# A change to a kernel

A Trainium2 kernel in raw Bass. Each change is traced through the code before it is run; then its result is given, and at the end why.

## The inputs

From the reference program:

~~~python
D_MODEL = 1024
BATCH = 1
SEQ = 512
DEPTH = 1
DEC_BATCH = 8
DEC_SEQ = 4
PAST_LEN = 2048
PAGE_SIZE = 128
H_A = 8
NOPE_DIM = 64
ROPE_DIM = 32
V_DIM = 64
Q_LORA = 768
KV_LORA = 256
MLA_THETA = 10000.0
H_B = 8
HD_B = 64
ROT_B = HD_B // 4
ROPE_THETA = 500000.0
DILATIONS = ((128, 1), (512, 4), (2048, 16))
WIN_MAX = 2048
BAND_BLOCK = 128
Q_BLOCK = 128
D_FF = -(-8 * D_MODEL // (3 * 256)) * 256
PLE_DIM = 256
EPS = 1e-6
NEG_INF = -1e30
B_WIDTH = H_B * HD_B
_A_END = Q_LORA + KV_LORA + ROPE_DIM
SPLIT_POINTS = (Q_LORA, Q_LORA + KV_LORA, _A_END, _A_END + B_WIDTH, _A_END + 2 * B_WIDTH)
IN_WIDTH = _A_END + 3 * B_WIDTH
MIX_WIDTH = H_A * V_DIM + H_B * HD_B
kernel_name = 'hybrid_mla_dilated_swa_decoder_step'
_drawn_inputs = setup_inputs
def setup_inputs(seed: int = 0) -> dict:
    key = jax.random.key(seed)
    keys = list(jax.random.split(key, 40))
    f32 = jnp.float32
    def nrm(shape, scale=1.0):
        return jax.random.normal(keys.pop(), shape, f32) * scale
    def gain(n):
        return 1.0 + 0.05 * jax.random.normal(keys.pop(), (DEPTH, n), f32)
    def dense(i, o):
        return nrm((DEPTH, i, o), i ** -0.5)
    n_pages = PAST_LEN // PAGE_SIZE
    n_used = DEC_BATCH * n_pages
    n_pool = n_used + max(1, n_used // 4)
    win_buf = min(WIN_MAX, PAST_LEN)
    page_table = jax.random.permutation(keys.pop(), n_pool)[:n_used].reshape(DEC_BATCH, n_pages).astype(jnp.int32)
    return {
        'x_prompt': nrm((BATCH, SEQ, D_MODEL)),
        'x_sample': nrm((DEC_BATCH, DEC_SEQ, D_MODEL)),
        'cache_latent': nrm((DEPTH, n_pool, PAGE_SIZE, KV_LORA)),
        'cache_krope': nrm((DEPTH, n_pool, PAGE_SIZE, ROPE_DIM)),
        'cache_swa_k': nrm((DEPTH, DEC_BATCH, win_buf, H_B, HD_B)),
        'cache_swa_v': nrm((DEPTH, DEC_BATCH, win_buf, H_B, HD_B)),
        'page_table': page_table,
        'p_prompt': nrm((DEPTH, BATCH, SEQ, PLE_DIM)),
        'p_sample': nrm((DEPTH, DEC_BATCH, DEC_SEQ, PLE_DIM)),
        'g_attn': gain(D_MODEL),
        'w_in': dense(D_MODEL, IN_WIDTH),
        'g_qa': gain(Q_LORA),
        'w_qb': dense(Q_LORA, H_A * (NOPE_DIM + ROPE_DIM)),
        'g_kva': gain(KV_LORA),
        'w_kvb': dense(KV_LORA, H_A * (NOPE_DIM + V_DIM)),
        'g_qn': gain(NOPE_DIM),
        'g_qr': gain(ROPE_DIM),
        'g_kn': gain(NOPE_DIM),
        'g_kr': gain(ROPE_DIM),
        'g_qs': gain(HD_B),
        'g_ks': gain(HD_B),
        'g_oa': gain(H_A * V_DIM),
        'g_ob': gain(B_WIDTH),
        'w_o': dense(MIX_WIDTH, D_MODEL),
        'g_ffn': gain(D_MODEL),
        'w_gate': dense(D_MODEL, D_FF),
        'w_up': dense(D_MODEL, D_FF),
        'w_down': dense(D_FF, D_MODEL),
        'g_ple': gain(D_MODEL),
        'w_ple_gate': dense(D_MODEL, D_MODEL),
        'b_ple_gate': nrm((DEPTH, D_MODEL), 0.02),
        'w_ple_proj': dense(PLE_DIM, D_MODEL),
    }
def setup_inputs(seed=0):
    import zlib
    import numpy as np
    out = dict(_drawn_inputs(seed))
    spreads = {}
    factors = {'g_qr': 5.034, 'g_kn': 2.971, 'g_ple': 8.0, 'b_ple_gate': 52.78}
    for name, (base, spread) in spreads.items():
        noise = np.random.default_rng([zlib.crc32(name.encode()), seed]).standard_normal(out[name].shape)
        drawn = base * np.exp(spread * noise) if base else spread * noise
        out[name] = __import__('jax').numpy.asarray(drawn.astype(out[name].dtype))
    for name, factor in factors.items():
        out[name] = (out[name] * factor).astype(out[name].dtype)
    return out
~~~

## The kernel

This version passes the check below. Parts that the changes do not touch are left out, as marked.

~~~python
from contextlib import ExitStack
import concourse.bass as bass
from concourse import mybir
F32 = mybir.dt.float32
F32R = mybir.dt.float32r
I32 = mybir.dt.int32
ACT = mybir.ActivationFunctionType
ALU = mybir.AluOpType
AX = mybir.AxisListType
ADD_ALL = bass.bass_isa.ReduceOp.add
MAX_ALL = bass.bass_isa.ReduceOp.max
P = 128
D = 1024
KD = D // P
NP_ = 512
NB, NQ = 8, 4
NS = NB * NQ
T = NP_ + NS
HT = T // 2
H = 8
NOPE, ROPE, HQ = 64, 32, 96
QL, KVL = 768, 256
KQ, KC = QL // P, KVL // P
DFF = 2816
KF = DFF // P
HD = 64
HP = H // 2
PAST, PAGE = 2048, 128
NPG = PAST // PAGE
POOL = 160
PLE = 256
EPS = 1e-6
NEG = -1e30
SC_A = HQ ** -0.5
SC_B = HD ** -0.5
NIN = 21
NU = 17
U_CQ, U_LAT, U_KR, U_QS, U_KS = 0, 6, 8, 9, 13
HALVES = (12, 10)
SLOT = HALVES[0] * P
REC = 512
STR = (PAST - REC) // 16
NKW = 896 + NS
LOOP_LINKS = 9
NT_W = 9
PR = 8
C_ONE, C_B64, C_B96, C_RS, C_RQ, C_ID = (i * P for i in range(6))
C_MA = 6 * P
C_MB = C_MA + 512
C_CS = C_MB + 512
C_SS = C_CS + T
C_CQ = C_SS + T
C_SQ = C_CQ + T
C_MN = C_SQ + T
C_MW = C_MN + NB * 32
C_MX = C_MW + 896
NC_ = C_MX + NB * 32
G_ATT, G_FFN, G_PLE, B_PLE, G_QA, G_KVA, G_Q, G_K, G_QS, G_KS, G_OA, G_OB, G_EPS, NG = (
    0, 8, 16, 24, 32, 38, 40, 41, 42, 43, 44, 48, 52, 53)
W_IN, W_QB = 0, NIN
W_O = W_QB + H
W_GU = W_O + KD
W_DN = W_GU + 2 * HALVES[0]
W_GU2 = W_DN + KD
W_DN2 = W_GU2 + 2 * HALVES[1]
W_PL = W_DN2 + KD
def build(nc, x, cst, gains, win, wqb, wk, wv, wkt, wo, wgu, wdn, wdn2, wpl, plt, pgt, pgk, pgl, ck, cv, pt,
          y, o_lat, o_kr, o_ks, o_vs, o_ck, o_cv):
    with ExitStack() as ctx:
        place = [-(-nc.sbuf_base // 32) * 32]
        def at(name, shape, off, dt=F32):
            return nc.alloc_sbuf_tensor_at(name, shape, dt, offset=off)
        def room(cols):
            off = place[0]
            place[0] = off + -(-cols * 4 // 32) * 32
            assert place[0] <= nc.sbuf_usable_end, place[0]
            return off
        def sb(name, shape, dt=F32):
            n = 1
            for x in shape[1:]:
                n *= x
            return at(name, shape, room(n), dt)
        def sem(name):
            return ctx.enter_context(nc.semaphore(name))
        hT = sb("hT", [P, KD, T])
        o_a, o_b, o_big = room(KD * T), room(KD * T), room(25 * T)
        aT = at("aT", [P, KD, T], o_a)
        aHi = at("aHi", [P, KD, T], o_a, F32R)
        aLo = at("aLo", [P, KD, T], o_b, F32R)
        big = at("big", [P, 25 * T], o_big)
        uT = big[:, 0:NU * T].rearrange("p (t n) -> p t n", n=T)
        QT = big[:, NU * T:].rearrange("p (t n) -> p t n", n=T)
# ... lines 93 to 100 left out
        KT = kv1[:, :].rearrange("p (t n) -> p t n", n=T)
# ... lines 102 to 115 left out
        C = sb("C", [P, NC_])
        G = sb("G", [P, NG])
        wK = sb("wK", [P, KC, 512])
        wV = sb("wV", [P, KC, 512])
        sq = sb("sq", [P, 2, T])
        R = sb("R", [P, 2, T])
        tmp = sb("tmp", [P, 2, T])
        att = at("att", [P, 4, 512], o_split)
        pr = att
        sqK = att[:, 0:2, :]
        sRaw = att[:, 2:4, :].rearrange("p a (t c) -> p (a t) c", c=64)
        S = sq[:, :, :].rearrange("p a n -> p (a n)")[:, 0:544].rearrange("p (t c) -> p t c", c=32)
        E = sq[:, :, :].rearrange("p a n -> p (a n)")[:, 544:1088].rearrange("p (t c) -> p t c", c=32)
# ... lines 129 to 147 left out
        mx = sb("mx", [P, 32])
        mxa = sb("mxa", [P, 32])
        es = sb("es", [P, 32])
        st = sb("st", [P, 16])
        ptab = sb("ptab", [1, NB * NPG], I32)
        ps = [ctx.enter_context(nc.psum_tensor(f"ps{i}", [P, 2, 512], F32)) for i in range(4)]
        s_c, s_c2, s_x, s_g, s_wk, s_wkt, s_plt, s_pt = (sem(n) for n in (
# ... lines 155 to 158 left out
        h_tmp, h_hi, h_lo, pl_hi, pl_lo = (sem(n) for n in ("hid_tmp", "hid_hi", "hid_lo", "plt_hi", "plt_lo"))
        cq_hi, cq_lo = sem("cq_hi"), sem("cq_lo")
        w_used = sem("unit_done")
        n_sq, n_squ, n_rt, n_out, n_rot, n_nc, n_rope = (sem(n) for n in (
            "norm_sq", "norm_summed", "norm_root", "norm_out", "rot_mm", "rope_cos", "rope_out"))
        vs_mm, vs_ev, in_ev, qb_ev, k_mm, k_ev, v_mm, v_ev = (sem(n) for n in (
            "vs_mm", "vs_ev", "in_ev", "qb_ev", "k_mm", "k_ev", "v_mm", "v_ev"))
# ... lines 166 to 186 left out
        out_c, out_s, out_y = sem("copies_out"), sem("states_out"), sem("y_out")
        def cm(off, rows=slice(0, P), n=P):
            return C[rows, off:off + n]
        FULL, LO, MID = slice(0, P), slice(0, HQ), slice(NOPE, HQ)
        groups = []
        def group(tiles, rows, ones, n, gain, w=T, rope=None, split=None):
            groups.append(dict(src=tiles, dst=tiles, rows=rows, ones=ones, n=n, gain=gain, w=w, rope=rope, split=split))
            return len(groups) - 1
        a_split = (aHi, aLo)
        g_x = group([hT[:, k, :] for k in range(KD)], FULL, cm(C_ONE), D, G_ATT, split=a_split)
        g_cq = group([uT[:, k, :] for k in range(KQ)], FULL, cm(C_ONE), QL, G_QA)
        g_lat = group([uT[:, U_LAT + k, :] for k in range(KC)], FULL, cm(C_ONE), KVL, G_KVA)
        g_kr = group([uT[MID, U_KR, :]], MID, C[MID, C_B96 + NOPE:C_B96 + HQ], ROPE, G_K, rope=(C_RQ, C_CQ, C_SQ))
        g_qs = [group([uT[:, U_QS + i, :]], FULL, cm(C_B64), HD, G_QS, rope=(C_RS, C_CS, C_SS)) for i in range(HP)]
        g_ks = [group([uT[:, U_KS + i, :]], FULL, cm(C_B64), HD, G_KS, rope=(C_RS, C_CS, C_SS)) for i in range(HP)]
        g_qh = [group([QT[LO, h, :]], LO, C[LO, C_B96:C_B96 + HQ], None, G_Q, rope=(C_RQ, C_CQ, C_SQ)) for h in range(H)]
        LOW = slice(0, NOPE)
        g_kh = [group([KT[LOW, h, 0:NP_]], LOW, C[LOW, C_B96:C_B96 + NOPE], NOPE, G_K, w=NP_) for h in range(H)]
        g_oa = group([aT[:, k, :] for k in range(HP)], FULL, cm(C_ONE), H * HD, G_OA, split=a_split)
        g_ob = group([aT[:, HP + k, :] for k in range(HP)], FULL, cm(C_ONE), H * HD, G_OB, split=(aHi[:, HP:KD, :], aLo[:, HP:KD, :]))
        g_f = group([hT[:, k, :] for k in range(KD)], FULL, cm(C_ONE), D, G_FFN, split=a_split)
        g_p = group([hT[:, k, :] for k in range(KD)], FULL, cm(C_ONE), D, G_PLE, split=a_split)
        tiles_before = [sum(len(g["src"]) for g in groups[:i]) for i in range(len(groups) + 1)]
        ropes_before = [sum(g["rope"] is not None for g in groups[:i]) for i in range(len(groups) + 1)]
        splits_before = [sum(len(g["src"]) for g in groups[:i] if g["split"]) for i in range(len(groups) + 1)]
        def norm_squares(g):
            q = groups[g]
            rows, w = q["rows"], q["w"]
            for j, src in enumerate(q["src"]):
                k = tiles_before[g] + j
                if k >= 2:
                    nc.scalar.wait_ge(n_squ, k - 1)
                nc.scalar.activation(sq[rows, k % 2, 0:w], src, ACT.Square).then_inc(n_sq, 1)
        def norm_root(g):
            q = groups[g]
            rows, w = q["rows"], q["w"]
            nc.scalar.wait_ge(n_squ, tiles_before[g + 1])
            if g >= 2:
                nc.scalar.wait_ge(n_out, g - 1)
            scale = 1.0 / q["n"] if rows == FULL else 1.0
            nc.scalar.activation(R[rows, g % 2, 0:w].rearrange("p (a n) -> p a n", a=2),
                                 ps[2 + g % 2][rows, :, 0:w // 2], ACT.Sqrt, scale=scale,
                                 bias=G[rows, G_EPS:G_EPS + 1]).then_inc(n_rt, 1)
        def act_hi(g):
            q = groups[g]
            for j in range(len(q["src"])):
                k = splits_before[g] + j
                nc.scalar.wait_ge(n_tmp, k + 1)
                nc.scalar.activation(q["split"][0][:, j, :], tmp[:, k % 2, :], ACT.Copy).then_inc(n_hi, 1)
        def act_norms(gs, between=None):
            norm_squares(gs[0])
            for i, g in enumerate(gs):
                if i + 1 < len(gs):
                    norm_squares(gs[i + 1])
                norm_root(g)
                if between and i == 0:
                    between()
                if groups[g]["split"]:
                    act_hi(g)
        def dve_lo(g, j):
            q = groups[g]
            k = splits_before[g] + j
            nc.vector.wait_ge(n_hi, k + 1)
            nc.vector.tensor_tensor(q["split"][1][:, j, :], tmp[:, k % 2, :], q["split"][0][:, j, :].bitcast(F32),
                                    ALU.subtract).then_inc(n_lo, 1)
        def act_weight(u, width, i=0):
            nc.scalar.wait_ge(w_in_[u % 2], i * 8 + 16 * (u // 2 + 1))
            if u >= 2:
                nc.scalar.wait_ge(w_used, i + (u - 1))
            nc.scalar.activation(wHi[:, u % 2, 0:width], ring[:, u % 2, 0:width], ACT.Copy).then_inc(w_hi, 1)
        def dve_weight(u, width, i=0):
            nc.vector.wait_ge(w_hi, i + (u + 1))
            nc.vector.tensor_tensor(wLo[:, u % 2, 0:width], ring[:, u % 2, 0:width], wHi[:, u % 2, 0:width].bitcast(F32),
                                    ALU.subtract).then_inc(w_lo, 1)
        def pe_norm(g):
            q = groups[g]
            rows, hw = q["rows"], q["w"] // 2
            if g >= 2:
                nc.tensor.wait_ge(n_rt, g - 1)
            for j in range(len(q["src"])):
                k = tiles_before[g] + j
                nc.tensor.wait_ge(n_sq, k + 1)
                for a in range(2):
                    last = nc.tensor.matmul(ps[2 + g % 2][rows, a, 0:hw], q["ones"], sq[rows, k % 2, a * hw:(a + 1) * hw],
                                            start=(j == 0), stop=(j == len(q["src"]) - 1))
                last.then_inc(n_squ, 1)
        def pe_rot(g):
            q = groups[g]
            rows, w, i = q["rows"], q["w"], ropes_before[g]
            nc.tensor.wait_ge(n_out, g + 1)
            if i >= 1:
                nc.tensor.wait_ge(n_rope, i)
            for a in range(2):
                last = nc.tensor.matmul(ps[1][rows, a, 0:HT], C[rows, q["rope"][0] + rows.start:q["rope"][0] + rows.stop],
                                        q["dst"][0][:, a * HT:(a + 1) * HT], start=True, stop=True)
            last.then_inc(n_rot, 1)
        def pe_norms(gs):
            for i, g in enumerate(gs):
                pe_norm(g)
                if i and groups[gs[i - 1]]["rope"]:
                    pe_rot(gs[i - 1])
            if groups[gs[-1]]["rope"]:
                pe_rot(gs[-1])
        def pool_cos(g):
            q = groups[g]
            rows, i = q["rows"], ropes_before[g]
            nc.gpsimd.wait_ge(n_out, g + 1)
            if i >= 1:
                nc.gpsimd.wait_ge(n_rope, i)
            nc.gpsimd.tensor_tensor(tmp[rows, 0, :], q["dst"][0], C[rows, q["rope"][1]:q["rope"][1] + T],
                                    ALU.mult).then_inc(n_nc, 1)
        chain = dict(base=0, n=0)
        def link(ins):
            chain["n"] += 1
            ins.then_inc(dve, 1)
            nc.vector.wait_ge(dve, chain["base"] + chain["n"])
        def dve_scale(g, between=None):
            q = groups[g]
            rows, w = q["rows"], q["w"]
            nc.vector.wait_ge(n_rt, g + 1)
            link(nc.vector.reciprocal(R[rows, g % 2, 0:w], R[rows, g % 2, 0:w]))
            for j, (src, dst) in enumerate(zip(q["src"], q["dst"])):
                gc = q["gain"] + (j if len(q["src"]) > 1 else 0)
                if q["split"]:
                    k = splits_before[g] + j
                    if k >= 2:
                        nc.vector.wait_ge(n_lo, k - 1)
                    nc.vector.scalar_tensor_tensor(out=tmp[:, k % 2, :], in0=src, scalar=G[rows, gc:gc + 1], in1=R[rows, g % 2, 0:w],
                                                   op0=ALU.mult, op1=ALU.mult).then_inc(n_tmp, 1)
                    if j == 1 and between:
                        between()
                    if j >= 1:
                        dve_lo(g, j - 1)
                    continue
                last = nc.vector.scalar_tensor_tensor(out=dst, in0=src, scalar=G[rows, gc:gc + 1], in1=R[rows, g % 2, 0:w],
                                                      op0=ALU.mult, op1=ALU.mult)
            if q["split"]:
                dve_lo(g, len(q["src"]) - 1)
                nc.vector.wait_ge(n_lo, splits_before[g + 1])
                nc.vector.sem_inc(n_out, 1)
            else:
                last.then_inc(n_out, 1)
        def dve_rope(g):
            q = groups[g]
            rows, i = q["rows"], ropes_before[g]
            nc.vector.wait_ge(n_rot, i + 1)
            link(nc.vector.tensor_tensor(tmp[rows, 1, :].rearrange("p (a n) -> p a n", a=2), ps[1][rows, :, 0:HT],
                                         C[rows, q["rope"][2]:q["rope"][2] + T].rearrange("p (a n) -> p a n", a=2),
                                         ALU.mult))
            nc.vector.wait_ge(n_nc, i + 1)
            nc.vector.tensor_tensor(q["dst"][0], tmp[rows, 0, :], tmp[rows, 1, :], ALU.add).then_inc(n_rope, 1)
        def dve_norms(gs):
            for i, g in enumerate(gs):
                dve_scale(g)
                if i and groups[gs[i - 1]]["rope"]:
                    dve_rope(gs[i - 1])
            if groups[gs[-1]]["rope"]:
                dve_rope(gs[-1])
        RUN1 = [g_cq, g_lat, g_kr]
        RUN2 = g_qs + g_ks
        RUN3 = g_qh + g_kh
        def mm3(u, cols, pair, rows, x, i=0, k0=0, nk=KD, kw=P, step=0, parts=None):
            if i is not None:
                nc.tensor.wait_ge(w_lo, i + (u + 1))
            hi, lo = wHi[:, u % 2, :], wLo[:, u % 2, :]
            for k in range(nk):
                if step:
                    nc.tensor.wait_ge(parts or n_lo, step + k)
                c = slice((k0 + k) * kw, (k0 + k) * kw + cols)
                for z, (w, xx) in enumerate(((hi, x[0]), (hi, x[1]), (lo, x[0]))):
                    for a in range(2):
                        ins = nc.tensor.matmul(pair[rows, a, 0:HT], w[:, c], xx[:, k, a * HT:(a + 1) * HT],
                                               start=(k == 0 and z == 0), stop=(k == nk - 1 and z == 2))
            return ins
        def sp_weight(u, src, i=0):
            if u >= 2:
                nc.sync.wait_ge(w_lo, i + (u - 1))
            nc.sync.dma_start(ring[:, u % 2, 0:src.shape[-1]], src).then_inc(w_in_[u % 2], 16)
        def sp_weight_loop(u0, n, src):
            pairs = src.rearrange("(f j) p n -> j f p n", j=2)
            with nc.sync.Fori(0, n // 2) as f:
                for j in range(2):
                    sp_weight(u0 + j, pairs[j, bass.ds(f, 1), :, :].rearrange("a p n -> p (a n)"), f * 2)
        units = [(h, i) for h in range(2 * H) for i in range(4)]
        def heads(h):
            if h < H:
                return QT[LO, h, :], KT[LO, h, :], vA
            r = slice((h % 2) * HD, (h % 2) * HD + HD)
            c = (h - H) // 2
            return uT[r, U_QS + c, :], uT[r, U_KS + c, :], vB
        W_WIDE, QB_WIDE, PL_WIDE = KD * P, KQ * HQ, (KD + 2) * P
        DN_WIDE = tuple(n * P for n in HALVES)
        block = ctx.enter_context(nc.Block())
        @block.sync
        def _(sp):
            sp.dma_start(hT[:, :, :], x).then_inc(s_x, 16)
            sp.dma_start(G[:, :], gains).then_inc(s_g, 16)
            sp.dma_start(C[:, 0:C_MA], cst[:, 0:C_MA]).then_inc(s_c, 16)
# ... lines 385 to 401 left out
                def load_page_T(t):
                    src = bass.ds(page[t], 1)
                    sp.dma_start(pgT[:, t % PR, :], pgt[src, :, :].rearrange("a p n -> p (a n)")).then_inc(pg_in[t % PR], 16)
                    sp.dma_start(pgR[MID, t % PR, :], pgk[src, :, :].rearrange("a p n -> p (a n)")).then_inc(pg_in[t % PR], 16)
# ... lines 406 to 437 left out
        def _(pool):
            HALF = (PAST - NQ) // 2
            def copy_k(b, z):
                c = slice(2 * z, 2 * z + 2)
                pool.dma_start(o_ck[b, c].rearrange("c p n -> (c p n)").rearrange("(a n) -> a n", a=32),
                               ck[b, c].rearrange("c p n -> (c p n)").rearrange("(a n) -> a n", a=32)).then_inc(out_c, 16)
            def copy_v(b, z):
                pool.dma_start(o_cv[b, z * HALF:(z + 1) * HALF, :],
                               cv[b, NQ + z * HALF:NQ + (z + 1) * HALF, :]).then_inc(out_c, 16)
# ... lines 447 to 455 left out
            pool.wait_ge(n_rope, 1 + len(RUN2))
            pool.dma_start(o_lat, uT[:, U_LAT:U_LAT + KC, :]).then_inc(out_s, 16)
            pool.dma_start(o_kr, uT[MID, U_KR, :]).then_inc(out_s, 16)
            pool.dma_start(o_ks, uT[:, U_KS:U_KS + HP, :]).then_inc(out_s, 16)
            pool.wait_ge(vs_ev, 5)
            pool.dma_start(o_vs.rearrange("(t p) n -> p t n", p=P), vB).then_inc(out_s, 16)
# ... lines 462 to 468 left out
            with pool.Fori(0, NB) as b:
                pool.wait_ge(m_sc, b)
                pool.tensor_copy(qa[:, :], qaAll[:, bass.ds(b, 1), :].rearrange("p a n -> p (a n)")).then_inc(q_st, 1)
                pool.wait_ge(q_st, b * 4 + 1)
                pool.tensor_copy(qr[MID, :], qrAll[MID, bass.ds(b, 1), :].rearrange("p a n -> p (a n)")).then_inc(q_st, 1)
                pool.wait_ge(q_st, b * 4 + 2)
                pool.tensor_copy(qw[:, 0:160].rearrange("p (c n) -> p c n", n=40)[:, :, 0:8],
                                 qwAll[:, bass.ds(b, 1), :].rearrange("p a (c n) -> p (a c) n", c=HP)).then_inc(q_st, 1)
                pool.wait_ge(q_st, b * 4 + 3)
                pool.tensor_copy(mNew[:, :], C[0:NS, bass.ds(b * 32 + C_MX, 32)]).then_inc(q_st, 1)
# ... lines 479 to 488 left out
        def _(act):
# ... lines 490 to 493 left out
            def in_copy(m):
                act.wait_ge(w_used, W_IN + m + 1)
                rows = MID if m == U_KR else FULL
                dst = uT[rows, m, :] if m < NU else QT[:, m - NU, :]
                act.activation(dst.rearrange("p (a n) -> p a n", a=2), ps[m % 2][rows, :, 0:HT], ACT.Copy).then_inc(in_ev, 1)
                act_weight(m + 2, W_WIDE if m + 2 < NIN else QB_WIDE)
            for m in range(U_QS):
                in_copy(m)
            act.wait_ge(in_ev, U_QS)
            act_norms(RUN1)
            for m in range(U_QS, NIN):
                in_copy(m)
            for k in range(KQ):
                act.wait_ge(n_out, g_cq + 1)
                act.activation(aHi[:, k, :], uT[:, k, :], ACT.Copy).then_inc(cq_hi, 1)
            for t in range(5):
                act.wait_ge(vs_mm, t + 1)
                act.activation(vB[:, t, :] if t < 4 else vNew[:, :], ps[1][0:P if t < 4 else NS, t % 2, :], ACT.Copy).then_inc(vs_ev, 1)
            for h in range(H):
                norm_squares(RUN2[h])
                act.wait_ge(w_used, W_QB + h + 1)
                act.activation(QT[LO, h, :].rearrange("p (a n) -> p a n", a=2), ps[0][LO, :, 0:HT], ACT.Copy).then_inc(qb_ev, 1)
                norm_root(RUN2[h])
                act_weight(W_QB + h + 2, QB_WIDE if h + 2 < H else W_WIDE) if h + 2 < H else None
            for h in range(H):
                act.wait_ge(k_mm, h + 1)
                act.activation(KT[LOW, h, 0:NP_], ps[0][LOW, h % 2, :], ACT.Copy).then_inc(k_ev, 1)
            for t in range(4):
                act.wait_ge(v_mm, t + 1)
                act.activation(vA[:, t, :], ps[0][:, t % 2, :], ACT.Copy).then_inc(v_ev, 1)
            act.wait_ge(v_mm, 5)
            act.wait_ge(n_rope, ropes_before[RUN2[-1] + 1])
            act.activation(tmp[0:NS, 0, 0:512], ps[0][0:NS, 0, :], ACT.Square).then_inc(kn_sq, 1)
            act.wait_ge(tn_mm, 1)
            act.activation(latNew[:, :], ps[0][0:NS, 1, 0:KVL], ACT.Copy).then_inc(tn_ev, 1)
            act.wait_ge(k_ev, H)
            act.wait_ge(qb_ev, H)
            act_norms(RUN3)
            act.wait_ge(kn_ss, 1)
            act.activation(rkN[:, :], rkN[:, :], ACT.Sqrt, scale=1.0 / NOPE, bias=G[0:NS, G_EPS:G_EPS + 1]).then_inc(k_rt, 1)
            for n in range(len(units) + 4):
                if n < len(units):
# ... lines 536 to 540 left out
                if n >= 4:
# ... lines 542 to 544 left out
                    if m >= 2:
                        act.wait_ge(a_pv, m - 1)
                    act.activation(prT[:, m % 2, 0:w], ps[1][:, m % 2, 0:w], ACT.Copy).then_inc(a_tc, 1)
            with act.Fori(0, NB) as b:
                act.wait_ge(w_nm, b + 1)
                act.activation(Sw[:, :], Sw[:, :], ACT.Exp, bias=sm[:, 5:6], accum_out=sm[:, 3:4]).then_inc(w_e, 1)
                for t in range(NPG):
                    act.wait_ge(k_raw, b * NPG + (t + 1))
# ... lines 553 to 558 left out
                act.activation(Rf[:, 0:256], ps[2][:, 0, 0:256], ACT.Copy)
                act.activation(Rf[0:NS, 256:288], ps[2][0:NS, 0, 256:288], ACT.Copy).then_inc(w_tc, 1)
                act.wait_ge(k_ss, b * NPG + NPG)
                act.activation(ssq[:, :], ssq[:, :], ACT.Sqrt, scale=1.0 / NOPE, bias=G[:, G_EPS:G_EPS + 1]).then_inc(k_rt, 1)
# ... lines 563 to 576 left out
                def gate_up(f, j, nxt):
                    act_weight(w0 + 2 * j + 2, nxt[0], f * 4)
                    act.wait_ge(w_used, f * 4 + (w0 + 2 * j + 2))
                    act.wait_ge(h_tmp, f * 2 + (before + j))
                    act.activation(tmp[:, j, :].rearrange("p (a n) -> p a n", a=2), ps[2 * j][:, :, 0:HT],
                                   ACT.Silu).then_inc(gu_act, 1)
                    act_weight(w0 + 2 * j + 3, nxt[1], f * 4)
                    act.wait_ge(h_tmp, f * 2 + (before + j + 1))
                    dst = hidHi[:, bass.ds(f * 2 + j, 1), :].rearrange("p a n -> p (a n)")
                    act.activation(dst, sq[:, j, :], ACT.Copy).then_inc(h_hi, 1)
# ... lines 587 to 601 left out
            act.wait_ge(s_plt, 16)
            act.activation(plHi[:, :, :], plT, ACT.Copy).then_inc(pl_hi, 1)
            act_norms([g_p])
            def act_ple(m, j, more):
                act.wait_ge(w_used, m + (W_PL + j + 1))
                act.wait_ge(pl_mul, m + j)
                act.activation(tmp[:, j, :].rearrange("p (a n) -> p a n", a=2), ps[2 * j][:, :, 0:HT],
                               ACT.Sigmoid, bias=G[:, bass.ds(m + (B_PLE + j), 1)]).then_inc(pl_act, 1)
                if more:
                    act_weight(W_PL + j + 2, PL_WIDE, m)
# ... lines 612 to 617 left out
        def _(pe):
# ... lines 619 to 621 left out
            def in_tile(m):
                if m >= 2:
                    pe.wait_ge(in_ev, m - 1)
                cols, rows = (HQ, LO) if m == U_KR else (P, FULL)
                mm3(W_IN + m, cols, ps[m % 2], rows, a_split, step=1 if m == 0 else 0).then_inc(w_used, 1)
            for m in range(U_QS + 2):
                in_tile(m)
            for g in RUN1:
                pe_norm(g)
            for m in range(U_QS + 2, NIN):
                in_tile(m)
            pe.wait_ge(in_ev, NIN)
            for t in range(5):
                n = P if t < 4 else NS
                if t >= 2:
# ... lines 637 to 643 left out
            for h in range(H):
                if h:
                    pe.wait_ge(qb_ev, h)
                mm3(W_QB + h, HQ, ps[0], LO, a_split, nk=KQ, kw=HQ, step=0 if h else 1, parts=cq_lo).then_inc(w_used, 1)
                pe_norm(RUN2[h])
                if h:
                    pe_rot(RUN2[h - 1])
            pe_rot(RUN2[-1])
            pe.wait_ge(s_wk, 32)
            pe.wait_ge(qb_ev, H)
# ... lines 654 to 673 left out
            pe.wait_ge(n_rope, ropes_before[-1])
            pe.wait_ge(n_out, g_kh[-1] + 1)
            pe.wait_ge(tn_ev, 1)
            pe.wait_ge(kn_sq, 1)
            for n in range(len(units) + 5):
                if n < len(units):
# ... lines 680 to 683 left out
                    mm(ps[0][:, n % 2, 0:(i + 1) * P], q[:, i * P:(i + 1) * P], k[:, 0:(i + 1) * P],
                       start=True, stop=True).then_inc(a_s, 1)
                if n >= 3 and n - 3 < len(units):
                    m = n - 3
# ... lines 688 to 795 left out
            for m in range(KD):
                if m >= 2:
                    pe.wait_ge(wo_ev, m - 1)
                mm3(W_O + m, P, ps[m % 2], FULL, a_split, step=0 if m else splits_before[g_oa] + 1).then_inc(w_used, 1)
            pe_norms([g_f])
            def pe_ffn(w0, wd, tiles, before):
                def gate_up(f, j, step=0):
                    pe.wait_ge(gu_ev[j], f + before // 2)
                    for z in range(2):
                        mm3(w0 + 2 * j + z, P, ps[2 * j + z], FULL, a_split, i=f * 4, step=0 if z else step).then_inc(w_used, 1)
                if not before:
                    gate_up(0, 0, splits_before[g_f] + 1)
# ... lines 808 to 812 left out
                with pe.Fori(0, KD // 2) as m:
                    for j in range(2):
                        pe.wait_ge(dn_ev[j], m + (KD // 2 if before else 0))
                        if j == 0:
                            pe.wait_ge(gu_ev[1], (before + tiles) // 2)
                        mm3(wd + j, P, ps[j], FULL, (hidHi, hidLo), i=m * 2, nk=tiles).then_inc(w_used, 1)
            pe_ffn(W_GU, W_DN, HALVES[0], 0)
            pe.wait_ge(dn_ev[0], KD // 2)
# ... lines 821 to 824 left out
            def ple(m, j, step=0):
                pe.wait_ge(pl_ev[j], m)
                mm3(W_PL + j, P, ps[2 * j], FULL, a_split, i=m * 2, step=step)
                mm3(W_PL + j, P, ps[2 * j + 1], FULL, (plHi, plLo), i=None, k0=KD, nk=2).then_inc(w_used, 1)
            ple(0, 0, splits_before[g_p] + 1)
            ple(0, 1)
# ... lines 831 to 834 left out
        def _(v):
            v.wait_ge(s_x, 16)
            v.wait_ge(s_g, 16)
            v.wait_ge(s_c, 16)
            dve_scale(g_x, lambda: (dve_weight(0, W_WIDE), dve_weight(1, W_WIDE)))
            def in_weight(m):
                dve_weight(m + 2, W_WIDE if m + 2 < NIN else QB_WIDE)
            for m in range(U_QS):
                in_weight(m)
            for g in RUN1:
                dve_scale(g)
            for m in range(U_QS, NIN):
                in_weight(m)
            v.wait_ge(w_used, NIN)
            for k in range(KQ):
                v.wait_ge(cq_hi, k + 1)
                v.tensor_tensor(aLo[:, k, :], uT[:, k, :], aHi[:, k, :].bitcast(F32), ALU.subtract).then_inc(cq_lo, 1)
            v.wait_ge(s_c2, 16)
            dve_rope(g_kr)
            for h in range(H):
                dve_scale(RUN2[h])
                if h + 2 < H:
                    dve_weight(W_QB + h + 2, QB_WIDE)
                if h:
                    dve_rope(RUN2[h - 1])
            dve_rope(RUN2[-1])
            v.wait_ge(n_rope, 1)
            v.wait_ge(w_used, W_QB + H)
            v.tensor_copy(KT[MID, :, 0:NP_], uT[MID, U_KR:U_KR + 1, 0:NP_].broadcast_to([ROPE, H, NP_])).then_inc(kr_b, 1)
            v.wait_ge(kn_sq, 1)
            v.tensor_reduce(rkN[:, :], tmp[0:NS, 0, 0:512].rearrange("p (h d) -> p h d", h=H), AX.X, ALU.add).then_inc(kn_ss, 1)
            v.wait_ge(qb_ev, H)
            v.wait_ge(k_ev, H)
# ... lines 868 to 870 left out
            for n in range(len(units) + 5):
                if n < len(units):
# ... lines 873 to 882 left out
                    v.wait_ge(a_sm, n + 1)
                    v.tensor_scalar(st[:, k:k + 1], st[:, 8 + k:9 + k], -1.0, None, ALU.mult).then_inc(a_nm, 1)
                if n >= 2 and n - 2 < len(units):
                    m = n - 2
# ... lines 887 to 889 left out
                    link(v.reciprocal(st[:, 12 + k:13 + k], st[:, 4 + k:5 + k]))
                    v.tensor_scalar(pr[:, k, 0:w], pr[:, k, 0:w], st[:, 12 + k:13 + k], None, ALU.mult).then_inc(a_p, 1)
                if n >= 5:
                    h, i = units[n - 5]
                    if i == 3 and h % 2 == 1:
                        c = h // 2
                        v.wait_ge(a_pv, n - 4)
                        v.tensor_copy(aT[:, c, 0:NP_], ps[2][:, c % 2, :]).then_inc(a_o, 1)
            v.wait_ge(n_rope, ropes_before[-1])
            v.tensor_scalar(qg[:, :, :], QT[LOW, :, NP_:T], G[LOW, G_K:G_K + 1], None, ALU.mult).then_inc(p_qg, 1)
            link(v.memset(S, NEG))
            link(v.memset(qw[:, :], 0.0))
# ... lines 902 to 982 left out
                def gate_up(f, j, nxt):
                    dve_weight(w0 + 2 * j + 2, nxt, f * 4)
                    v.wait_ge(gu_act, f * 2 + (before + j + 1))
                    v.tensor_tensor(sq[:, j, :].rearrange("p (a n) -> p a n", a=2), ps[2 * j + 1][:, :, 0:HT],
                                    tmp[:, j, :].rearrange("p (a n) -> p a n", a=2), ALU.mult).then_inc(h_tmp, 1)
                    dve_weight(w0 + 2 * j + 3, nxt, f * 4)
                    v.wait_ge(h_hi, f * 2 + (before + j + 1))
                    one = bass.ds(f * 2 + j, 1)
                    v.tensor_tensor(hidLo[:, one, :].rearrange("p a n -> p (a n)"), sq[:, j, :],
                                    hidHi[:, one, :].rearrange("p a n -> p (a n)").bitcast(F32), ALU.subtract).then_inc(h_lo, 1)
                    v.sem_inc(gu_ev[j], 1)
# ... lines 994 to 999 left out
                def down(m, j, u, wide, i):
                    dve_weight(u, wide, i)
                    v.wait_ge(w_used, m + (wd + j + 1))
                    h2 = hT[:, bass.ds(m + j, 1), :].rearrange("p t (a n) -> p (t a) n", a=2)
                    v.tensor_tensor(h2, ps[j][:, :, 0:HT], h2, ALU.add).then_inc(dn_ev[j], 1)
# ... lines 1005 to 1016 left out
            def ple(m, j, more):
                v.wait_ge(pl_act, m + (j + 1))
                t2 = tmp[:, j, :].rearrange("p (a n) -> p a n", a=2)
                o2 = sq[:, j, :].rearrange("p (a n) -> p a n", a=2)
                v.tensor_tensor(o2, ps[2 * j + 1][:, :, 0:HT], t2, ALU.mult).then_inc(pl_mul, 1)
                if more:
                    dve_weight(W_PL + j + 2, PL_WIDE, m)
                v.wait_ge(pl_mul, m + (j + 1))
                h2 = hT[:, bass.ds(m + j, 1), :].rearrange("p t (a n) -> p (t a) n", a=2)
                v.tensor_tensor(h2, o2, h2, ALU.add).then_inc(pl_ev[j], 1)
# ... lines 1027 to 1031 left out
def constants():
# ... lines 1033 to 1041 left out
    pos = np.concatenate([np.arange(NP_), np.tile(PAST + np.arange(NQ), NB)]).astype(np.float32)
    def rope(rot, cs, sn, starts, half, theta):
        inv = np.float32(theta) ** (-np.arange(half, dtype=np.float32) / np.float32(half))
        ang = pos[None] * inv[:, None]
        c[:, cs:cs + T] = 1
        for s0 in starts:
            for j in range(half):
                a, b = s0 + j, s0 + half + j
                c[b, rot + a] = -1
                c[a, rot + b] = 1
                c[a, cs:cs + T] = c[b, cs:cs + T] = np.cos(ang[j])
                c[a, sn:sn + T] = c[b, sn:sn + T] = np.sin(ang[j])
    rope(C_RS, C_CS, C_SS, (0, 64), 8, 500000.0)
    rope(C_RQ, C_CQ, C_SQ, (64,), 16, 10000.0)
    def multiplicity(dist):
        n = sum((dist >= 0) & (dist <= w) & (dist % d == 0) for w, d in ((128, 1), (512, 4), (2048, 16)))
        return np.where(n > 0, np.log(np.maximum(n, 1)) / SC_B, NEG)
# ... lines 1059 to 1065 left out
    c[:NS, C_MW:C_MW + 896] = np.tile(multiplicity(PAST + q[:, None] - key[None]), (H, 1))
    for b in range(NB):
# ... lines 1068 to 1072 left out
        c[:NS, C_MN + b * 32:C_MN + (b + 1) * 32] = np.tile(np.where(same & (dist >= 0), 0, NEG), (1, H))
        c[:NS, C_MX + b * 32:C_MX + (b + 1) * 32] = np.tile(np.where(same_t, multiplicity(dist_t), NEG), (H, 1))
    return c
def kernel(**inputs):
# ... lines 1077 to 1080 left out
    def tiles(w, width, start=0):
        k = w.shape[0] // P
        return w[:, start:start + width].reshape(k, P, width).transpose(1, 0, 2).reshape(P, k * width)
    def feat(x):
        return x.T.reshape(-1, P, x.shape[0]).transpose(1, 0, 2)
# ... lines 1086 to 1132 left out
    args = [nc.dram_tensor(f"in_{k}", v.shape, mybir.dt.from_np(v.dtype), kind="ExternalInput").ap() for k, v in arr.items()]
    args += [nc.dram_tensor(f"out_{k}", s, F32, kind="ExternalOutput").ap() for k, s in outs.items()]
# ... lines 1135 to 1137 left out
    def rows(x, width):
        x = x.reshape(width, T).T
        return x[:NP_], x[NP_:]
# ... lines 1141 to 1152 left out
~~~

## The check

Each version is built for the chip and then run in the instruction-level simulator with its race detector on. The run must end, and the outputs must be finite and agree with the reference within bounds. A version can fail by a data race, a semaphore race, a deadlock, NaN or inf, wrong values, a read of memory that it has not written, or a refusal by the build. The simulator fills memory that was never written with NaN and refuses most reads of bytes that still belong to an earlier tile. The race detector takes semaphore waits and drains, with what follows from them, as order. Queue order serves between TensorE's matmuls and transposes, except in the row-tile case below; on another engine it does not order a compute instruction's write after an earlier compute instruction's read, whatever the distance. It also counts as data races, when nothing orders them, two engines on one PSUM bank and 32-partition quadrant, reads included; two matmuls from different row tiles of one tiling mode into one bank and quadrant; and two Pool instructions in which different Q7 cores both read or both write the same 16 partitions, the cores being counted from each operand's start partition. A wait on an engine's compute instruction covers its earlier compute instructions. Most reads of SBUF or PSUM bytes last written under another tensor's name are refused, padding included.

## Change 1, to the kernel above

~~~diff
--- before.py
+++ after.py
@@ -33,6 +33,7 @@
 NEG = -1e30
 SC_A = HQ ** -0.5
 SC_B = HD ** -0.5
+STARTS = (0, P, 2 * P, 3 * P, T - P)
 NIN = 21
 NU = 17
 U_CQ, U_LAT, U_KR, U_QS, U_KS = 0, 6, 8, 9, 13
@@ -118,7 +119,7 @@
         wK = sb("wK", [P, KC, 512])
         wV = sb("wV", [P, KC, 512])
         sq = sb("sq", [P, 2, T])
-        R = sb("R", [P, 2, T])
+        R = sb("R", [P, 2, len(STARTS) * P])
         tmp = sb("tmp", [P, 2, T])
         att = at("att", [P, 4, 512], o_split)
         pr = att
@@ -148,6 +149,7 @@
         mx = sb("mx", [P, 32])
         mxa = sb("mxa", [P, 32])
         es = sb("es", [P, 32])
+        rms = sb("rms", [P, 2, 2 * len(STARTS)])
         st = sb("st", [P, 16])
         ptab = sb("ptab", [1, NB * NPG], I32)
         ps = [ctx.enter_context(nc.psum_tensor(f"ps{i}", [P, 2, 512], F32)) for i in range(4)]
@@ -159,6 +161,7 @@
         h_tmp, h_hi, h_lo, pl_hi, pl_lo = (sem(n) for n in ("hid_tmp", "hid_hi", "hid_lo", "plt_hi", "plt_lo"))
         cq_hi, cq_lo = sem("cq_hi"), sem("cq_lo")
         w_used = sem("unit_done")
+        n_rc, n_rep, n_bc = sem("norm_reciprocal"), sem("norm_repeated"), sem("norm_spread")
         n_sq, n_squ, n_rt, n_out, n_rot, n_nc, n_rope = (sem(n) for n in (
             "norm_sq", "norm_summed", "norm_root", "norm_out", "rot_mm", "rope_cos", "rope_out"))
         vs_mm, vs_ev, in_ev, qb_ev, k_mm, k_ev, v_mm, v_ev = (sem(n) for n in (
@@ -193,22 +196,31 @@
             groups.append(dict(src=tiles, dst=tiles, rows=rows, ones=ones, n=n, gain=gain, w=w, rope=rope, split=split))
             return len(groups) - 1
         a_split = (aHi, aLo)
-        g_x = group([hT[:, k, :] for k in range(KD)], FULL, cm(C_ONE), D, G_ATT, split=a_split)
-        g_cq = group([uT[:, k, :] for k in range(KQ)], FULL, cm(C_ONE), QL, G_QA)
-        g_lat = group([uT[:, U_LAT + k, :] for k in range(KC)], FULL, cm(C_ONE), KVL, G_KVA)
-        g_kr = group([uT[MID, U_KR, :]], MID, C[MID, C_B96 + NOPE:C_B96 + HQ], ROPE, G_K, rope=(C_RQ, C_CQ, C_SQ))
-        g_qs = [group([uT[:, U_QS + i, :]], FULL, cm(C_B64), HD, G_QS, rope=(C_RS, C_CS, C_SS)) for i in range(HP)]
-        g_ks = [group([uT[:, U_KS + i, :]], FULL, cm(C_B64), HD, G_KS, rope=(C_RS, C_CS, C_SS)) for i in range(HP)]
-        g_qh = [group([QT[LO, h, :]], LO, C[LO, C_B96:C_B96 + HQ], None, G_Q, rope=(C_RQ, C_CQ, C_SQ)) for h in range(H)]
+        ONE, TWO, B96 = C[:, C_ONE:C_ONE + 1], C[:, C_B64:C_B64 + P:HD], C[LO, C_B96:C_B96 + P:NOPE]
+        g_x = group([hT[:, k, :] for k in range(KD)], FULL, ONE, D, G_ATT, split=a_split)
+        g_cq = group([uT[:, k, :] for k in range(KQ)], FULL, ONE, QL, G_QA)
+        g_lat = group([uT[:, U_LAT + k, :] for k in range(KC)], FULL, ONE, KVL, G_KVA)
+        g_kr = group([uT[MID, U_KR, :]], MID, C[MID, C_B96 + NOPE:C_B96 + NOPE + 1], ROPE, G_K, rope=(C_RQ, C_CQ, C_SQ))
+        g_qs = [group([uT[:, U_QS + i, :]], FULL, TWO, HD, G_QS, rope=(C_RS, C_CS, C_SS)) for i in range(HP)]
+        g_ks = [group([uT[:, U_KS + i, :]], FULL, TWO, HD, G_KS, rope=(C_RS, C_CS, C_SS)) for i in range(HP)]
+        g_qh = [group([QT[LO, h, :]], LO, B96, None, G_Q, rope=(C_RQ, C_CQ, C_SQ)) for h in range(H)]
         LOW = slice(0, NOPE)
-        g_kh = [group([KT[LOW, h, 0:NP_]], LOW, C[LOW, C_B96:C_B96 + NOPE], NOPE, G_K, w=NP_) for h in range(H)]
-        g_oa = group([aT[:, k, :] for k in range(HP)], FULL, cm(C_ONE), H * HD, G_OA, split=a_split)
-        g_ob = group([aT[:, HP + k, :] for k in range(HP)], FULL, cm(C_ONE), H * HD, G_OB, split=(aHi[:, HP:KD, :], aLo[:, HP:KD, :]))
-        g_f = group([hT[:, k, :] for k in range(KD)], FULL, cm(C_ONE), D, G_FFN, split=a_split)
-        g_p = group([hT[:, k, :] for k in range(KD)], FULL, cm(C_ONE), D, G_PLE, split=a_split)
+        g_kh = [group([KT[LOW, h, 0:NP_]], LOW, C[LOW, C_B96:C_B96 + 1], NOPE, G_K, w=NP_) for h in range(H)]
+        g_oa = group([aT[:, k, :] for k in range(HP)], FULL, ONE, H * HD, G_OA, split=a_split)
+        g_ob = group([aT[:, HP + k, :] for k in range(HP)], FULL, ONE, H * HD, G_OB, split=(aHi[:, HP:KD, :], aLo[:, HP:KD, :]))
+        g_f = group([hT[:, k, :] for k in range(KD)], FULL, ONE, D, G_FFN, split=a_split)
+        g_p = group([hT[:, k, :] for k in range(KD)], FULL, ONE, D, G_PLE, split=a_split)
         tiles_before = [sum(len(g["src"]) for g in groups[:i]) for i in range(len(groups) + 1)]
         ropes_before = [sum(g["rope"] is not None for g in groups[:i]) for i in range(len(groups) + 1)]
+        reps_before = [sum(g["ones"].shape[-1] == 2 for g in groups[:i]) for i in range(len(groups) + 1)]
         splits_before = [sum(len(g["src"]) for g in groups[:i] if g["split"]) for i in range(len(groups) + 1)]
+        def chunks(g):
+            return len(STARTS) if groups[g]["w"] == T else 4, groups[g]["ones"].shape[-1]
+        def sums_at(g):
+            n, nh = chunks(g)
+            return ps[2 + g % 2][:, 1, NOPE:NOPE + n * nh]
+        def spread(g, rows):
+            return ps[2 + g % 2][rows, :, :].rearrange("p a n -> p (a n)")[:, 0:groups[g]["w"]]
         def norm_squares(g):
             q = groups[g]
             rows, w = q["rows"], q["w"]
@@ -219,14 +231,20 @@
                 nc.scalar.activation(sq[rows, k % 2, 0:w], src, ACT.Square).then_inc(n_sq, 1)
         def norm_root(g):
             q = groups[g]
-            rows, w = q["rows"], q["w"]
+            n, nh = chunks(g)
             nc.scalar.wait_ge(n_squ, tiles_before[g + 1])
             if g >= 2:
-                nc.scalar.wait_ge(n_out, g - 1)
-            scale = 1.0 / q["n"] if rows == FULL else 1.0
-            nc.scalar.activation(R[rows, g % 2, 0:w].rearrange("p (a n) -> p a n", a=2),
-                                 ps[2 + g % 2][rows, :, 0:w // 2], ACT.Sqrt, scale=scale,
-                                 bias=G[rows, G_EPS:G_EPS + 1]).then_inc(n_rt, 1)
+                nc.scalar.wait_ge(n_bc, g - 1)
+            scale = 1.0 / q["n"] if q["rows"] == FULL else 1.0
+            nc.scalar.activation(rms[:, g % 2, 0:n * nh], sums_at(g), ACT.Sqrt, scale=scale,
+                                 bias=G[:, G_EPS:G_EPS + 1]).then_inc(n_rt, 1)
+        def act_repeat(g):
+            n, nh = chunks(g)
+            if nh == 1:
+                return
+            nc.scalar.wait_ge(n_rc, g + 1)
+            nc.scalar.activation(R[:, g % 2, 0:n * P].rearrange("p (m r) -> p m r", r=HD),
+                                 rms[:, g % 2, 0:n * nh].unsqueeze(2).broadcast_to([P, n * nh, HD]), ACT.Copy).then_inc(n_rep, 1)
         def act_hi(g):
             q = groups[g]
             for j in range(len(q["src"])):
@@ -239,10 +257,13 @@
                 if i + 1 < len(gs):
                     norm_squares(gs[i + 1])
                 norm_root(g)
+                act_repeat(g)
                 if between and i == 0:
                     between()
-                if groups[g]["split"]:
-                    act_hi(g)
+                if i and groups[gs[i - 1]]["split"]:
+                    act_hi(gs[i - 1])
+            if groups[gs[-1]]["split"]:
+                act_hi(gs[-1])
         def dve_lo(g, j):
             q = groups[g]
             k = splits_before[g] + j
@@ -260,16 +281,34 @@
                                     ALU.subtract).then_inc(w_lo, 1)
         def pe_norm(g):
             q = groups[g]
-            rows, hw = q["rows"], q["w"] // 2
+            n, nh = chunks(g)
             if g >= 2:
                 nc.tensor.wait_ge(n_rt, g - 1)
             for j in range(len(q["src"])):
                 k = tiles_before[g] + j
                 nc.tensor.wait_ge(n_sq, k + 1)
-                for a in range(2):
-                    last = nc.tensor.matmul(ps[2 + g % 2][rows, a, 0:hw], q["ones"], sq[rows, k % 2, a * hw:(a + 1) * hw],
-                                            start=(j == 0), stop=(j == len(q["src"]) - 1))
+                for c in range(n):
+                    last = nc.tensor.matmul(sums_at(g)[:, c * nh:(c + 1) * nh], sq[q["rows"], k % 2, STARTS[c]:STARTS[c] + P],
+                                            q["ones"], start=(j == 0 and c == 0),
+                                            stop=(j == len(q["src"]) - 1 and c == n - 1))
                 last.then_inc(n_squ, 1)
+        def pe_spread(g):
+            n, nh = chunks(g)
+            if nh == 1:
+                nc.tensor.wait_ge(n_rc, g + 1)
+            else:
+                nc.tensor.wait_ge(n_rep, reps_before[g] + 1)
+            if g >= 2:
+                nc.tensor.wait_ge(n_out, g - 1)
+            for c in range(n):
+                new = 0 if c < 4 else P - NS
+                if nh == 1:
+                    src = rms[:, g % 2, c:c + 1].broadcast_to([P, P])
+                else:
+                    src = R[:, g % 2, c * P:(c + 1) * P]
+                last = nc.tensor.matmul(ps[2 + g % 2][:, c // 4, (c % 4) * P:(c % 4) * P + P - new], src,
+                                        C[:, C_ID + new:C_ID + P], start=True, stop=True, is_transpose=c < 4)
+            last.then_inc(n_bc, 1)
         def pe_rot(g):
             q = groups[g]
             rows, w, i = q["rows"], q["w"], ropes_before[g]
@@ -281,12 +320,13 @@
                                         q["dst"][0][:, a * HT:(a + 1) * HT], start=True, stop=True)
             last.then_inc(n_rot, 1)
         def pe_norms(gs):
-            for i, g in enumerate(gs):
-                pe_norm(g)
-                if i and groups[gs[i - 1]]["rope"]:
-                    pe_rot(gs[i - 1])
-            if groups[gs[-1]]["rope"]:
-                pe_rot(gs[-1])
+            for i in range(len(gs) + 2):
+                if i < len(gs):
+                    pe_norm(gs[i])
+                if 1 <= i <= len(gs):
+                    pe_spread(gs[i - 1])
+                if i >= 2 and groups[gs[i - 2]]["rope"]:
+                    pe_rot(gs[i - 2])
         def pool_cos(g):
             q = groups[g]
             rows, i = q["rows"], ropes_before[g]
@@ -300,25 +340,28 @@
             chain["n"] += 1
             ins.then_inc(dve, 1)
             nc.vector.wait_ge(dve, chain["base"] + chain["n"])
+        def dve_recip(g):
+            n, nh = chunks(g)
+            nc.vector.wait_ge(n_rt, g + 1)
+            nc.vector.reciprocal(rms[:, g % 2, 0:n * nh], rms[:, g % 2, 0:n * nh]).then_inc(n_rc, 1)
         def dve_scale(g, between=None):
             q = groups[g]
             rows, w = q["rows"], q["w"]
-            nc.vector.wait_ge(n_rt, g + 1)
-            link(nc.vector.reciprocal(R[rows, g % 2, 0:w], R[rows, g % 2, 0:w]))
+            nc.vector.wait_ge(n_bc, g + 1)
             for j, (src, dst) in enumerate(zip(q["src"], q["dst"])):
                 gc = q["gain"] + (j if len(q["src"]) > 1 else 0)
                 if q["split"]:
                     k = splits_before[g] + j
                     if k >= 2:
                         nc.vector.wait_ge(n_lo, k - 1)
-                    nc.vector.scalar_tensor_tensor(out=tmp[:, k % 2, :], in0=src, scalar=G[rows, gc:gc + 1], in1=R[rows, g % 2, 0:w],
+                    nc.vector.scalar_tensor_tensor(out=tmp[:, k % 2, :], in0=src, scalar=G[rows, gc:gc + 1], in1=spread(g, rows),
                                                    op0=ALU.mult, op1=ALU.mult).then_inc(n_tmp, 1)
                     if j == 1 and between:
                         between()
                     if j >= 1:
                         dve_lo(g, j - 1)
                     continue
-                last = nc.vector.scalar_tensor_tensor(out=dst, in0=src, scalar=G[rows, gc:gc + 1], in1=R[rows, g % 2, 0:w],
+                last = nc.vector.scalar_tensor_tensor(out=dst, in0=src, scalar=G[rows, gc:gc + 1], in1=spread(g, rows),
                                                       op0=ALU.mult, op1=ALU.mult)
             if q["split"]:
                 dve_lo(g, len(q["src"]) - 1)
@@ -336,12 +379,13 @@
             nc.vector.wait_ge(n_nc, i + 1)
             nc.vector.tensor_tensor(q["dst"][0], tmp[rows, 0, :], tmp[rows, 1, :], ALU.add).then_inc(n_rope, 1)
         def dve_norms(gs):
-            for i, g in enumerate(gs):
-                dve_scale(g)
-                if i and groups[gs[i - 1]]["rope"]:
-                    dve_rope(gs[i - 1])
-            if groups[gs[-1]]["rope"]:
-                dve_rope(gs[-1])
+            for i in range(len(gs) + 2):
+                if i < len(gs):
+                    dve_recip(gs[i])
+                if 1 <= i <= len(gs):
+                    dve_scale(gs[i - 1])
+                if i >= 2 and groups[gs[i - 2]]["rope"]:
+                    dve_rope(gs[i - 2])
         RUN1 = [g_cq, g_lat, g_kr]
         RUN2 = g_qs + g_ks
         RUN3 = g_qh + g_kh
@@ -497,11 +541,11 @@
                 dst = uT[rows, m, :] if m < NU else QT[:, m - NU, :]
                 act.activation(dst.rearrange("p (a n) -> p a n", a=2), ps[m % 2][rows, :, 0:HT], ACT.Copy).then_inc(in_ev, 1)
                 act_weight(m + 2, W_WIDE if m + 2 < NIN else QB_WIDE)
-            for m in range(U_QS):
+            for m in range(U_QS + 2):
                 in_copy(m)
             act.wait_ge(in_ev, U_QS)
             act_norms(RUN1)
-            for m in range(U_QS, NIN):
+            for m in range(U_QS + 2, NIN):
                 in_copy(m)
             for k in range(KQ):
                 act.wait_ge(n_out, g_cq + 1)
@@ -514,6 +558,7 @@
                 act.wait_ge(w_used, W_QB + h + 1)
                 act.activation(QT[LO, h, :].rearrange("p (a n) -> p a n", a=2), ps[0][LO, :, 0:HT], ACT.Copy).then_inc(qb_ev, 1)
                 norm_root(RUN2[h])
+                act_repeat(RUN2[h])
                 act_weight(W_QB + h + 2, QB_WIDE if h + 2 < H else W_WIDE) if h + 2 < H else None
             for h in range(H):
                 act.wait_ge(k_mm, h + 1)
@@ -630,6 +675,8 @@
                 pe_norm(g)
             for m in range(U_QS + 2, NIN):
                 in_tile(m)
+                if m - U_QS - 2 < len(RUN1):
+                    pe_spread(RUN1[m - U_QS - 2])
             pe.wait_ge(in_ev, NIN)
             for t in range(5):
                 n = P if t < 4 else NS
@@ -646,8 +693,12 @@
                     pe.wait_ge(qb_ev, h)
                 mm3(W_QB + h, HQ, ps[0], LO, a_split, nk=KQ, kw=HQ, step=0 if h else 1, parts=cq_lo).then_inc(w_used, 1)
                 pe_norm(RUN2[h])
-                if h:
-                    pe_rot(RUN2[h - 1])
+                if h >= 1:
+                    pe_spread(RUN2[h - 1])
+                if h >= 2:
+                    pe_rot(RUN2[h - 2])
+            pe_spread(RUN2[-1])
+            pe_rot(RUN2[-2])
             pe_rot(RUN2[-1])
             pe.wait_ge(s_wk, 32)
             pe.wait_ge(qb_ev, H)
@@ -836,14 +887,19 @@
             v.wait_ge(s_x, 16)
             v.wait_ge(s_g, 16)
             v.wait_ge(s_c, 16)
+            dve_recip(g_x)
             dve_scale(g_x, lambda: (dve_weight(0, W_WIDE), dve_weight(1, W_WIDE)))
             def in_weight(m):
                 dve_weight(m + 2, W_WIDE if m + 2 < NIN else QB_WIDE)
-            for m in range(U_QS):
+            for m in range(U_QS + 2):
                 in_weight(m)
-            for g in RUN1:
-                dve_scale(g)
-            for m in range(U_QS, NIN):
+            dve_recip(g_cq)
+            dve_recip(g_lat)
+            dve_scale(g_cq)
+            dve_recip(g_kr)
+            dve_scale(g_lat)
+            dve_scale(g_kr)
+            for m in range(U_QS + 2, NIN):
                 in_weight(m)
             v.wait_ge(w_used, NIN)
             for k in range(KQ):
@@ -852,11 +908,15 @@
             v.wait_ge(s_c2, 16)
             dve_rope(g_kr)
             for h in range(H):
-                dve_scale(RUN2[h])
+                dve_recip(RUN2[h])
                 if h + 2 < H:
                     dve_weight(W_QB + h + 2, QB_WIDE)
-                if h:
-                    dve_rope(RUN2[h - 1])
+                if h >= 1:
+                    dve_scale(RUN2[h - 1])
+                if h >= 2:
+                    dve_rope(RUN2[h - 2])
+            dve_scale(RUN2[-1])
+            dve_rope(RUN2[-2])
             dve_rope(RUN2[-1])
             v.wait_ge(n_rope, 1)
             v.wait_ge(w_used, W_QB + H)
~~~

### Trace

1. The diff, hunk by hunk.
- `STARTS = (0,128,256,384,416)`: five token chunks.
- `R` grows from 544 to 640 columns per slot. New `rms` is [P,2,10]. Together they add 768 + 80 bytes.
- New semaphores `n_rc`, `n_rep`, `n_bc`.
- Groups take one or two ones-columns. `reps_before`, `chunks`, `sums_at` (bank 1 of `ps[2+g%2]`, columns from 64) and `spread` (columns 0..w, so bank 0 and bank 1 columns 0..31) are added.
- `norm_root` reads `sums_at`, writes `rms`, and waits `n_bc` where it waited `n_out`. `act_repeat` is added.
- `act_norms` delays `act_hi` by one group.
- `pe_norm` swaps its operands. `pe_spread` is added, and `pe_norms` is staggered.
- `dve_recip` is added. `dve_scale` reads PSUM. `dve_norms` is staggered.
- ScalarE, TensorE and VectorE schedules change around RUN1 and RUN2.

2. Sums. For g_x, j=0 c=0 has `start=True`, and chunks 1..4 have `start=False`. The Trainium skill's PSUM page says `first_mm` clears the bits of the bank over the written quadrants and that a clear bit means overwrite. Chunks 1..4 therefore overwrite columns 65..68 at j=0, and every chunk adds from j=1. The output is [128 tokens, nh]. Two-column groups use 64..73. These are fp32 outputs within one bank, so the form is legal.

3. Chunk 4. `STARTS[4]`=416 covers tokens 416..543. In `pe_spread`, new=96 and the moving operand is identity columns 96..127, so the output is tokens 512..543 in bank 1, columns 0..31. They do not overlap column 64. `spread` flattened to 544 columns reads exactly 512+32. For w=512, n=4 and only bank 0 is written and read. The values close.

4. Two-column groups. `TWO` takes columns 0 and 64 of the block matrix. `act_repeat` writes R column m*64+r from rms m, so chunk c has 64 copies of head 0 and then 64 of head 1. Transposed, partitions 0..63 and 64..127 get their own factor. All 640 or 512 columns used are written before `n_rep`. `reps_before[g]+1` counts only these groups. This closes. `dve_recip` works in place on the slots `norm_root` wrote, after `n_rt`.

5. g_x, group 0. `pe_norm(0)`, root, `dve_recip(g_x)`, spread(0), then `dve_scale` after `n_bc`≥1. Does the later root(2) meet scale(0) in `ps[2]`? `in_tile(0)` has `step=1` and waits `n_lo` up to 8, so `w_used`≥1 lies behind all eight scale operations of g_x. `in_copy(0)` waits for it before RUN1's roots. This pair is ordered.

6. RUN1, with groups cq=1, lat=2, kr=3. Groups 1 and 3 share `ps[3]`. TensorE order is norm(1), norm(2), norm(3), in_tile(11), spread(1), in_tile(12), spread(2), in_tile(13), spread(3). Does spread(1) destroy the sums of group 3? It writes bank 1 columns 0..31 with `start=True`. That clears bits and leaves the data in 64..68, and group 3 has no further accumulation. The values stay.

7. Is ScalarE's root(3) ordered with the others on `ps[3]` bank 1? It waits `n_squ` and `nc.scalar.wait_ge(n_bc, g - 1)`, which is `n_bc`≥2. That follows spread(1), so the TensorE write is ordered. VectorE's sequence is recip(1), recip(2), scale(1), recip(3). `dve_scale(g_cq)` waits `nc.vector.wait_ge(n_bc, g + 1)`, also `n_bc`≥2. It then runs six operations whose `in1=spread(g, rows)` reads all 128 partitions of `ps[3]`, both banks.

8. Root(3) reads `ps[3][:, 1, 64:69]`, and scale(1) reads `ps[3][:, 1, 0:32]`. Could recip(2) or recip(3) order them? recip(2) waits `n_rt`≥3, which is root(2), one instruction too early. recip(3) waits `n_rt`≥4 but comes after scale(1) on VectorE. From the other side, root(3) no longer waits `n_out`≥2, the old line. One increment of `n_bc` therefore releases both engines onto one bank in all four quadrants. The Trainium skill's PSUM page counts ScalarE-read against VectorE-read on disjoint columns of one bank as a collision, and the check counts reads too. The pair is unordered on every schedule.

9. Similar pairs in RUN2. TensorE norm(g) writes bank 1 after only `n_rt`≥g-1 and its squares, while scale(g-2) reads that bank. For local h=2, VectorE runs recip(1), the weight, then scale(0). ScalarE reaches squares(2) after `act_repeat(1)`, which waits recip(1), an instruction earlier than scale(0). TensorE's `mm3` at h=2 needs the weight split made in VectorE's iteration 0, also earlier. No `n_out` wait that covers scale(0) precedes norm(2). This is a second unguarded bank, a write against a read.

10. Does TensorE get through RUN1 at all? `in_tile(11)` needs `w_lo`≥12 and `in_tile(12)` needs 13. VectorE makes units 0 and 1 in g_x and then `in_weight(0..10)`, units 2..12, so `w_lo` reaches 13. Both pass, and `in_ev`≥11 holds from ScalarE's copies 0..10. `in_tile(13)` needs `w_lo`≥14.

11. Unit 13 comes from `in_weight(11)`, in the loop after `dve_scale(g_kr)`. That scale waits `n_bc`≥4, which is spread(kr). TensorE issues `pe_spread(RUN1[2])` at m=13, after `in_tile(13)`. TensorE waits on `w_lo` 14 and VectorE waits on `n_bc` 4. ScalarE goes on to `in_copy(11)` and `in_copy(12)` but cannot supply a `w_lo`. This is a certain cycle.

12. Which is met first? The cycle closes when VectorE stands at scale(kr), behind scale(cq), recip(kr) and scale(lat). recip(kr) itself needs root(3), so both members of the step 8 pair have run before VectorE can stand there. TensorE has issued spread(1) and spread(2) by then, so the blocked wait does not hide the pair.

13. Remaining places. `act_norms` with a single split group runs `act_hi` after the loop, as needed. `tmp`, `n_tmp` and `n_lo` counts are unchanged. RUN2's tail spreads group 7, then does both rotations. VectorE's tail does scale, rope, rope, and the `n_rope` totals match. The FFN bodies are partly left out and do not bear on RUN1. The added SBUF is small.

14. Weighing. Two faults are certain: ScalarE and VectorE reading `ps[3]` bank 1 together after `n_bc`≥2, and the wait cycle between `in_tile(13)` and `dve_scale(g_kr)`. The bank pair runs earlier in the program, and a detector working during the run should stop on it. The hang would be the report only if the detector let that pair go by. The forecast is a data race on a PSUM bank, with deadlock as the nearest alternative.

Verdict before the run: it fails with a data race (chance of passing: 2 in 100).

### Result

The version failed with a data race.

~~~text
PsumBankConflict: PSUM bank conflict (core 0): Activation READ(ps3) and the earlier DVE READ(ps3) both use PSUM bank 7, partitions 0-31, and nothing orders them: the earlier instruction is DVE instruction #38 and engine Activation is only synchronized with DVE instructions through #31.
Prior Instruction I-6985 : DVE TensorScalarPtr out=[dt.float32@big_53_set+2720:[[13600, 128], [1, 544]]] in=[dt.float32@big_53_set+2720:[[13600, 128], [1, 544]], dt.float32@G_66_set+37:[[53, 128], [1, 1]], dt.float32@ps3_set:[[1024, 128], [1, 544]]] op0=AluOpType.mult reverse0=False op1=AluOpType.mult reverse1=False apply_transpose=False is_tensor_scalar_addr=False is_scalar_tensor_tensor=True is_tensor_tensor_scan=False negate_second_output=False  update:S[norm_out]++1
Current Instruction I-1077 : ACT Activation wait:S[norm_spread]>=2 out=[dt.float32@rms_85_set+10:[[20, 128], [1, 5]]] in=[dt.float32@ps3_set+576:[[1024, 128], [1, 5]], dt.float32@G_66_set+52:[[53, 128], [1, 1]], 1, 0] func=ActivationFunctionType.Sqrt  update:S[norm_root]++1
~~~

## Trying a fix

Step 8 found this: the message's ACT Sqrt is root(3), reading `ps3` behind `norm_spread`>=2, and DVE #38 is `dve_scale(g_cq)`'s last read of bank 7. Both readers and writers need `n_out`. Steps 9 and 11 name the other faults mended here: `pe_norm` and RUN1's cycle.

~~~diff
--- before.py
+++ after.py
@@ -235,5 +235,5 @@
             nc.scalar.wait_ge(n_squ, tiles_before[g + 1])
             if g >= 2:
-                nc.scalar.wait_ge(n_bc, g - 1)
+                nc.scalar.wait_ge(n_out, g - 1)
             scale = 1.0 / q["n"] if q["rows"] == FULL else 1.0
             nc.scalar.activation(rms[:, g % 2, 0:n * nh], sums_at(g), ACT.Sqrt, scale=scale,
@@ -284,5 +284,5 @@
             n, nh = chunks(g)
             if g >= 2:
-                nc.tensor.wait_ge(n_rt, g - 1)
+                nc.tensor.wait_ge(n_out, g - 1)
             for j in range(len(q["src"])):
                 k = tiles_before[g] + j
@@ -672,10 +672,14 @@
             for m in range(U_QS + 2):
                 in_tile(m)
-            for g in RUN1:
+            for g in RUN1[:2]:
                 pe_norm(g)
             for m in range(U_QS + 2, NIN):
                 in_tile(m)
-                if m - U_QS - 2 < len(RUN1):
-                    pe_spread(RUN1[m - U_QS - 2])
+                if m == U_QS + 2:
+                    pe_spread(g_cq)
+                    pe_norm(g_kr)
+                if m == U_QS + 3:
+                    pe_spread(g_lat)
+                    pe_spread(g_kr)
             pe.wait_ge(in_ev, NIN)
             for t in range(5):
~~~

`n_out`>=g-1 puts root(g) and norm(g) behind scale(g-2), and through `n_bc` and `n_rc` behind the old counts as well. Norm(3) now follows spread(1), which scale(1) needs, and all RUN1 spreads precede `in_tile(13)`, so no wait there needs `w_lo` 14. The staggered loops of RUN2 and RUN3 stay free of cycles. The risk lies in the left-out callers of the norms and in values or aliases that the stop at root(3) hid. Chance of passing: 77 in 100.

The patched version passed the check.

The pass confirms that the three edits together satisfy the check; it was not run on a chip, and no hunk was tested alone. The `n_out` waits cure both bank pairs, and placing `pe_spread(g_kr)` before `in_tile(13)` removes the cycle. Given up: `norm_root(g)` and `pe_norm(g)` can no longer overlap `dve_scale(g-2)`, and in RUN1 `pe_norm(g_kr)` now follows `pe_spread(g_cq)`. The rest of the change stays.

## Why change 1 failed

Two engines may not use one PSUM bank in one 32-partition quadrant unordered, even for two reads of disjoint columns. The check states this rule, and the Trainium skill's PSUM page agrees, giving error 1004 and mostly wrong data for colliding reads. A chip would be harmed whenever the two reads overlap in time.

Before the change, `dve_scale` read its factors from `R` in SBUF, and only after `norm_root` of its own group. So `dve_scale` did not read these banks at all. The root's wait for `n_out` kept it from overwriting the slot of `R` that the scale of two groups earlier still read; once the factors lie in PSUM, that wait is also what keeps the two engines off one bank.

The cycle has a rule of its own: a producer may not stand behind a wait that only a step which its consumer takes after waiting for that producer can release. A wait for an earlier step of the consumer is allowed if that step needs nothing issued behind the wait, as `n_out` in the patched `pe_norm` shows. Before the change, `dve_scale(g_kr)` needed only `n_rt` from ScalarE, so VectorE could go on to unit 13 without any TensorE step placed after `in_tile(13)`.

The trace in hindsight. Step 8 decided it, with the exact pair and the missing `n_out` wait. Two details are false. Step 4, "All 640 or 512 columns": every two-column group has w=T, so it is always 5·128=640. Step 13, "RUN2's tail spreads group 7": by the numbering of steps 5 to 8, `RUN2[-1]` is group 11; 7 is only its local index. The first result settles which fault is reported first. The RUN2 pair of step 9 and the cycle of step 11 hold in the printed code, but no run reported either. The patched version has neither: `pe_norm` waits for `n_out`, and `pe_spread(g_kr)` precedes `in_tile(13)`.

To carry over. When a vector operand moves from SBUF into a PSUM tensor that also holds another group's sums, check every engine's access to that bank, reads and disjoint columns included, and see whether one semaphore value releases two of them.
